# A change to a kernel

A Trainium2 kernel in Tile. Each change is traced through the code before it is run; then its result is given, and at the end why.

## The inputs

From the reference program:

~~~python
D_MODEL = 1024
BATCH = 1
SEQ = 256
DEPTH = 2
CTX_LEN = 256
GRID_W = 64
EPS = 1e-6
ADA_CHUNKS = 9
D_FF = 2816
FFN_RESIDUAL_WEIGHT = 0.5
D_MIX = D_MODEL
MLA_HEADS = 8
NOPE_DIM = 64
ROPE_DIM = 32
AXIS_DIM = ROPE_DIM // 2
QK_HEAD_DIM = NOPE_DIM + ROPE_DIM
V_HEAD_DIM = 64
Q_LORA = 384
KV_LORA = 256
ATT_WIDTH = MLA_HEADS * V_HEAD_DIM
ROPE_BASE = 10000.0
Q_BLOCK = 128
SG_GROUPS = 4
SG_GROUP_DIM = 64
SG_WIDTH = SG_GROUPS * SG_GROUP_DIM
CHUNK = 128
CONV_WIDTH = 256
CONV_K = 3
OFF_KV = Q_LORA
OFF_KPE = OFF_KV + KV_LORA
OFF_SG = OFF_KPE + ROPE_DIM
OFF_CONV = OFF_SG + 2 * SG_WIDTH
MIX_IN_DIM = OFF_CONV + 3 * CONV_WIDTH
kernel_name = 'hybrid_mla_sgu_shortconv_macaron_dit'
_drawn_inputs = setup_inputs
def setup_inputs(seed: int = 0) -> dict:
    key = jax.random.key(seed)
    ks = iter(jax.random.split(key, 40))
    def nrm(shape, scale):
        return jax.random.normal(next(ks), shape, jnp.float32) * scale
    def gain(shape):
        return 1.0 + nrm(shape, 0.02)
    L, D = DEPTH, D_MODEL
    return {
        'x': nrm((BATCH, SEQ, D), 1.0),
        'c': nrm((BATCH, D), 1.0),
        'ctx': nrm((BATCH, CTX_LEN, D), 1.0),
        'c_ctx': nrm((D,), 1.0),
        'w_ada': nrm((L, D, ADA_CHUNKS * D), 0.5 * D ** -0.5),
        'b_ada': nrm((L, ADA_CHUNKS * D), 0.02),
        'g_ffn1': gain((L, D)),
        'w_ffn1_in': nrm((L, D, 2 * D_FF), D ** -0.5),
        'w_ffn1_out': nrm((L, D_FF, D), D_FF ** -0.5),
        'g_mix': gain((L, D)),
        'w_mix_in': nrm((L, D, MIX_IN_DIM), D ** -0.5),
        'g_q_lat': gain((L, Q_LORA)),
        'w_q_up': nrm((L, Q_LORA, MLA_HEADS * QK_HEAD_DIM), Q_LORA ** -0.5),
        'g_kv_lat': gain((L, KV_LORA)),
        'w_kv_up': nrm((L, KV_LORA, MLA_HEADS * (NOPE_DIM + V_HEAD_DIM)), KV_LORA ** -0.5),
        'g_q_head': gain((L, QK_HEAD_DIM)),
        'g_k_head': gain((L, QK_HEAD_DIM)),
        'g_sgu': gain((L, SG_GROUPS, SG_GROUP_DIM)),
        'w_spatial': nrm((L, SG_GROUPS, CHUNK, CHUNK), CHUNK ** -0.5),
        'b_spatial': 1.0 + nrm((L, SG_GROUPS, CHUNK), 0.02),
        'w_conv': nrm((L, CONV_K, CONV_WIDTH), CONV_K ** -0.5),
        'g_out': gain((L, D_MIX)),
        'w_mix_out': nrm((L, D_MIX, D), D_MIX ** -0.5),
        'g_ffn2': gain((L, D)),
        'w_ffn2_in': nrm((L, D, 2 * D_FF), D ** -0.5),
        'w_ffn2_out': nrm((L, D_FF, D), D_FF ** -0.5),
    }
def setup_inputs(seed=0):
    import zlib
    import numpy as np
    out = dict(_drawn_inputs(seed))
    spreads = {}
    factors = {'g_ffn1': 8.0,
     'g_mix': 5.738,
     'g_q_lat': 8.0,
     'g_kv_lat': 8.0,
     'g_q_head': 8.0,
     'g_k_head': 8.0,
     'g_sgu': 64.0,
     'b_spatial': 64.0,
     'g_out': 26.887,
     'g_ffn2': 8.0}
    for name, (base, spread) in spreads.items():
        noise = np.random.default_rng([zlib.crc32(name.encode()), seed]).standard_normal(out[name].shape)
        drawn = base * np.exp(spread * noise) if base else spread * noise
        out[name] = __import__('jax').numpy.asarray(drawn.astype(out[name].dtype))
    for name, factor in factors.items():
        out[name] = (out[name] * factor).astype(out[name].dtype)
    return out
~~~

## The kernel

This version passes the check below. Parts that the changes do not touch are left out, as marked.

~~~python
from contextlib import ExitStack
import concourse.bass as bass
import concourse.tile as tile
from concourse import mybir
from concourse._compat import with_exitstack
from concourse.masks import make_identity
F32 = mybir.dt.float32
F32R = mybir.dt.float32r
AF = mybir.ActivationFunctionType
ALU = mybir.AluOpType
AX = mybir.AxisListType
PSUM = bass.MemoryType.PSUM
L = 2
D = 1024
DK = 8
NLAT = 256
NTOK = 512
DFF = 2816
NPAIR = 22
EPS = 1e-6
H = 8
NOPE = 64
ROPE = 32
QK = 96
VD = 64
QL = 384
KVL = 256
QSCALE = QK ** -0.5
LAT = slice(0, 256)
CTX = slice(256, 512)
RAWB = 6
RAWN = 1024
SUBB = 5
SUBN = 1024
VECS = [("b_ada", 72), ("g_ffn1", 8), ("g_mix", 8), ("g_ffn2", 8), ("g_q_lat", 3), ("g_kv_lat", 2),
        ("g_out", 8), ("w_conv", 6), ("gqn", 1), ("gkn", 1), ("b_sp", 4)]
VOFF = {}
# ... lines 38 to 41 left out
NVEC = _o
ROWS = [("gq_pe", 32), ("gq_pp", 32), ("gk_pe", 32), ("gk_pp", 32), ("g_sgu", 256)]
ROFF = {}
# ... lines 45 to 48 left out
NROW = _o
SPARE = "spare"
class Weights:
# ... lines 52 to 54 left out
        self.subs = []
# ... lines 56 to 78 left out
    def pump(self, preps=None):
        nc = self.nc
        go = True
        left = preps if preps is not None else (0 if self.hold else 1 << 30)
        while go:
            go = False
            while self.dma_i < len(self.raws) and self.dma_i < self.raw_pref + RAWB:
                raw = self.raws[self.dma_i]
                t = self.pool.tile([128, RAWN], F32, tag="raw", name="raw", bufs=RAWB)
                nc.sync.dma_start(out=t[:, 0:raw["n"]], in_=raw["ap"])
                self.raw_t[self.dma_i] = t
                self.dma_i += 1
                go = True
            while left > 0 and self.prep_i < len(self.subs) and self.prep_i < self.sub_pref + SUBB:
                if self.subs[self.prep_i] is None:
                    self.sub_t[self.prep_i] = self._parts(F32)
                    self.prep_i += 1
                    left -= 1
                    continue
                r, (off, n, gains) = self.subs[self.prep_i]
                if r >= self.dma_i:
                    break
                left -= 1
                eng = nc.gpsimd if self.low == "g" or (self.low == "a" and self.prep_i % 2) else nc.vector
                t = self.raw_t[r]
                hi, lo = self._parts()
                step = n // len(gains)
                for i, g in enumerate(gains):
                    a, b = i * step, (i + 1) * step
                    src = t[:, off + a:off + b]
                    if g is None:
                        nc.scalar.activation(hi[:, a:b], src, AF.Copy)
                        eng.tensor_tensor(lo[:, a:b], src, hi[:, a:b].bitcast(F32), ALU.subtract)
                    else:
                        nc.scalar.activation(hi[:, a:b], src, AF.Copy, scale=g())
                        nc.vector.scalar_tensor_tensor(
                            lo[:, a:b], src, g(), hi[:, a:b].bitcast(F32), ALU.mult, ALU.subtract)
                self.sub_t[self.prep_i] = (hi, lo)
                self.prep_i += 1
                self.raw_left[r] -= 1
                if self.raw_left[r] == 0:
                    self._raw_done(r)
                go = True
    def _parts(self, dt=F32R):
        return [self.pool.tile([128, SUBN], dt, tag=t, name=t, bufs=SUBB) for t in ("whi", "wlo")]
    def _raw_done(self, r):
        self.raw_fin[r] = True
        while self.raw_pref < len(self.raws) and self.raw_fin[self.raw_pref]:
            self.raw_pref += 1
    def take(self):
        self.pump()
        i = self.use_i
        self.use_i += 1
        if i not in self.sub_t:
            self.pump(i + 1 - self.prep_i)
        assert i in self.sub_t, f"weight {i} of {len(self.subs)} is not prepared"
        hi, lo = self.sub_t.pop(i)
        return i, hi, lo
    def done(self, i):
        self.sub_fin[i] = True
        while self.sub_pref < len(self.subs) and self.sub_fin[self.sub_pref]:
            self.sub_pref += 1
        self.pump()
    def take_raw(self):
        self.pump()
        r = self.adas[self.ada_i]
        self.ada_i += 1
        assert r in self.raw_t, f"raw {r} is not loaded"
        return r, self.raw_t[r]
    def done_raw(self, r):
        self._raw_done(r)
        self.pump()
@with_exitstack
def hybrid_trunk_kernel(ctx: ExitStack, tc: tile.TileContext, io: dict, out: bass.AP):
    nc = tc.nc
    PE, ACT, DVE, SP = nc.tensor, nc.scalar, nc.vector, nc.sync
    cp = ctx.enter_context(tc.tile_pool(name="const", bufs=1))
    wp = ctx.enter_context(tc.tile_pool(name="w", bufs=1))
    hp = ctx.enter_context(tc.tile_pool(name="h", bufs=1))
    xp = ctx.enter_context(tc.tile_pool(name="x", bufs=1))
    tp = ctx.enter_context(tc.tile_pool(name="t", bufs=1))
    ps = ctx.enter_context(tc.tile_pool(name="ps", bufs=1, space=PSUM))
    ident = cp.tile([128, 128], F32, name="ident")
    ones = cp.tile([128, 128], F32, name="ones")
    epsc = cp.tile([128, 1], F32, name="epsc")
    scr = cp.tile([128, 1], F32, name="scr")
    cs = cp.tile([128, DK, 32], F32, name="cs")
    craw = cp.tile([128, DK, 2], F32, name="craw")
    vec = cp.tile([128, L, NVEC], F32, name="vec")
    trig = cp.tile([128, 2, 2, 32], F32, name="trig")
    mods = cp.tile([128, L, 9, DK, 2], F32, name="mods")
    amod = cp.tile([128, L, 3, DK, 2], F32, name="amod")
    qtab = cp.tile([128, 2, 2, 32], F32, name="qtab")
    ktab = cp.tile([128, 2, 2, 32], F32, name="ktab")
    gqk = cp.tile([128, 1], F32, name="gqk")
    h = hp.tile([128, DK, NTOK], F32, name="h")
    def vcol(l, name, j=0, n=1):
        o, _ = VOFF[name]
        return vec[:, l, o + j:o + j + n]
    def rowv(l, name):
        o, n = ROFF[name]
        return st["row"][:, o:o + n]
    def mm_bank():
        return ps.tile([128, 512], F32, tag="mm", name="mm", bufs=6)
    def tr_bank():
        return mm_bank()
    def sm_bank():
        return ps.tile([128, 512], F32, tag="sm", name="sm", bufs=2)
    def temp(n, tag, bufs=2, dt=F32):
        return tp.tile([128, n], dt, tag=tag, name=tag, bufs=bufs)
    def new_scratch():
        t = tp.tile([128, 4, 256], F32, tag="scratch", name="scratch", bufs=1)
        st["scr"], st["scr_u"], st["scr_d"] = t, 0, 0
        return t
    def scr_u():
        st["scr_u"] ^= 1
        return st["scr"][:, st["scr_u"]]
    def scr_d():
        st["scr_d"] ^= 1
        return st["scr"][:, 2 + st["scr_d"]]
    def preload(func):
        ACT.activation(scr, ones[:, 0:1], func)
    st = {}
    def wspec(ap, n, subs, gains=None):
        off, out_ = 0, []
        for i, m in enumerate(subs):
            out_.append({"ap": ap[:, off:off + m], "n": m, "subs": [(0, m, [None] if gains is None else gains[i])]})
            off += m
        assert off == n
        return out_
    jobs = []
    def job(fn, specs=(), ada=False, lead=2):
        flat = []
        for x in specs:
            flat += x if isinstance(x, list) else [x]
        jobs.append((fn, flat, ada, lead))
    pend = []
    def ada_tile(l, c, t):
        half, part = divmod(t, 4)
        def fn(W):
            r, raw = W.take_raw()
            if part == 0:
                st["ada"] = new_scratch()
            acc = st["ada"][:, :, :].rearrange("p (s q) n -> p s (q n)", s=2)
            for kk in range(2):
                k = 2 * part + kk
                src = raw[:, 512 * kk:512 * kk + 512]
                for s in range(2):
                    cv = cs[:, k, s:s + 1]
                    if k == 0:
                        DVE.tensor_scalar(acc[:, s], src, cv, None, ALU.mult)
                    else:
                        DVE.scalar_tensor_tensor(acc[:, s], src, cv, acc[:, s], ALU.mult, ALU.add)
            W.done_raw(r)
            if part == 3:
                a = st["ada"]
                pend.append([2, lambda: ada_sum(l, c, half, a)])
        return fn
    def ada_sum(l, c, half, acc):
        bank = sm_bank()
        for g in range(4):
            PE.matmul(bank[32 * g:32 * g + 32, 0:256], lhsT=ones[:, 0:32], rhs=acc[:, g], start=True, stop=True,
                      skip_group_check=True)
        sb = temp(512, "sa", 2)
        ACT.activation(sb[:, 0:256], bank[:, 0:256], AF.Copy)
        pend.append([1, lambda: ada_finish(l, c, half, sb)])
    def ada_finish(l, c, half, sb):
        trb = sm_bank()
        for e in range(2):
            PE.transpose(trb[:, 128 * e:128 * e + 128], sb[:, 128 * e:128 * e + 128], ident)
        v = trb[:, 0:256].rearrange("p (e s q m) -> p s q e m", e=2, s=2, q=2)[:, :, :, :, 0]
        ks = slice(4 * half, 4 * half + 4)
        m = mods[:, l, c, ks]
        o, _ = VOFF["b_ada"]
        bias = vec[:, l, o + 8 * c + 4 * half:o + 8 * c + 4 * half + 4].rearrange("p (q e) -> p q e", q=2)
        bias = bias.unsqueeze(1).broadcast_to([128, 2, 2, 2])
        DVE.tensor_tensor(m.rearrange("p (q e) s -> p s q e", q=2), v, bias, ALU.add)
        if c in (1, 4, 7):
            i = c // 3
            g = vcol(l, ("g_ffn1", "g_mix", "g_ffn2")[i], 4 * half, 4).unsqueeze(2).broadcast_to([128, 4, 2])
            DVE.scalar_tensor_tensor(amod[:, l, i, ks], m, 1.0, g, ALU.add, ALU.mult)
        if c in (2, 8):
            DVE.tensor_scalar(m, m, 0.5, None, ALU.mult)
    def ada_spec(l, c, t):
        return {"ap": io["w_ada"][9 * l + c - 2, :, 1024 * t:1024 * t + 1024], "n": 1024, "subs": []}
    ada_queue = []
    def ada_job(lead=4):
        if ada_queue:
            l, c, t = ada_queue.pop(0)
            job(ada_tile(l, c, t), [ada_spec(l, c, t)], ada=True, lead=lead)
    def stats(acc, sl, n):
        fin = stats_a(acc, sl, n)
        return fin()
    def stats_a(acc, sl, n):
        bank = sm_bank()
        nt = (sl.stop - sl.start) // 128
        for i in range(nt):
            PE.matmul(bank[:, i:i + 1], lhsT=acc[:, sl.start + 128 * i:sl.start + 128 * i + 128],
                      rhs=ones[:, 0:1], start=True, stop=True)
        m = temp(2, "st_m", 4)
        r = temp(2, "st_r", 4)
        DVE.tensor_scalar(m, bank[:, 0:nt], 1.0 / n, EPS, ALU.mult, ALU.add)
        ACT.activation(m, m, AF.Sqrt)
        def fin():
            DVE.reciprocal(r, m)
            dg = scr_d()
            for i in range(nt):
                DVE.tensor_scalar(dg[:, 128 * i:128 * i + 128], ident, r[:, i:i + 1], None, ALU.mult)
            return dg
        return fin
    def bcast(dg):
        bank = sm_bank()
        PE.matmul(bank[:, 0:256], lhsT=ones, rhs=dg, start=True, stop=True)
        return bank
    def split_norm(src, dst_h, dst_l, rb, a, b=None, eng=None):
        eng = eng or DVE
        u = scr_u()
        DVE.scalar_tensor_tensor(u, src, a, rb, ALU.mult, ALU.mult)
        if b is None:
            ACT.activation(dst_h, u, AF.Copy)
            return lambda: eng.tensor_tensor(dst_l, u, dst_h.bitcast(F32), ALU.subtract)
        ACT.activation(dst_h, u, AF.Identity, bias=b)
        return lambda: eng.scalar_tensor_tensor(dst_l, u, b, dst_h.bitcast(F32), ALU.add, ALU.subtract)
    st["xh"] = xp.tile([128, DK, NTOK], F32R, name="xh")
    st["xl"] = xp.tile([128, DK, NTOK], F32R, name="xl")
    def mod_chunk(l, i, k, half, rb):
        s = 0 if half is LAT else 1
        return split_norm(h[:, k, half], st["xh"][:, k, half], st["xl"][:, k, half], rb,
                          amod[:, l, i, k, s:s + 1], mods[:, l, 3 * i, k, s:s + 1])
    def staggered(makers):
        last = None
        for m in makers:
            nxt = m()
            if last:
                last()
            last = nxt
            yield
        last()
        yield
    def mm3(bank, wh, wl, xh, xl, first, last):
        PE.matmul(bank, lhsT=wh, rhs=xh, start=first, stop=False)
        PE.matmul(bank, lhsT=wh, rhs=xl, start=False, stop=False)
        PE.matmul(bank, lhsT=wl, rhs=xh, start=False, stop=last)
    def mm3x(bank, xh, xl, wh, wl, first, last):
        PE.matmul(bank, lhsT=xh, rhs=wh, start=first, stop=False)
        PE.matmul(bank, lhsT=xh, rhs=wl, start=False, stop=False)
        PE.matmul(bank, lhsT=xl, rhs=wh, start=False, stop=last)
    def resid(l, gc, j, bank, half, first, last_use=False):
        s = 0 if half is LAT else 1
        w = slice(0, 256)
        src = bank[:, half] if bank.shape[1] == 512 and not isinstance(bank, tuple) else bank
        DVE.scalar_tensor_tensor(h[:, j, half], src, mods[:, l, gc, j, s:s + 1], h[:, j, half], ALU.mult, ALU.add)
        if last_use:
            return
        acc = st["acc"]
        if first:
            ACT.activation(acc[:, half], h[:, j, half], AF.Square)
        else:
            sq = temp(256, "sq", 2)
            ACT.activation(sq, h[:, j, half], AF.Square)
            DVE.tensor_tensor(acc[:, half], acc[:, half], sq, ALU.add)
    def new_acc():
        st["acc"] = tp.tile([128, NTOK], F32, tag="acc", name="acc", bufs=1)
    def chain(l, i, half):
        fin = stats_a(st["acc"], half, D)
        yield
        dg = fin()
        yield
        rb = bcast(dg)[:, 0:256]
        yield
        yield from staggered([lambda k=k: mod_chunk(l, i, k, half, rb) for k in range(DK)])
    def step(gen, n=1):
        for _ in range(n):
            if next(gen, "end") == "end":
                return
    def finish(gen):
        for _ in gen:
            pass
    def ffn(l, which, ntok, tail, first=None):
# ... lines 358 to 360 left out
        def in_spec(m):
            return wspec(wi[l, m], 2048, [1024, 1024])
        def half_mm(bank, sub, sl):
            _, wh, wl = sub
            for k in range(DK):
                mm3(bank[:, sl], wh[:, 128 * k:128 * k + 128], wl[:, 128 * k:128 * k + 128],
                    st["xh"][:, k, sl], st["xl"][:, k, sl], k == 0, k == DK - 1)
        def evac(m, ba, bb):
            n = ntok
            sa = temp(512, "sa", 2)
            ACT.activation(sa[:, 0:n], ba[:, 0:n], AF.Silu)
            DVE.tensor_tensor(sa[:, 0:n], sa[:, 0:n], bb[:, 0:n], ALU.mult)
            ACT.activation(st["gh"][:, m, 0:n], sa[:, 0:n], AF.Copy)
            DVE.tensor_tensor(st["gl"][:, m, 0:n], sa[:, 0:n], st["gh"][:, m, 0:n].bitcast(F32), ALU.subtract)
        def start(W):
            st["gpool"] = ExitStack()
            gp = st["gpool"].enter_context(tc.tile_pool(name=f"g{l}{which}", bufs=1))
            st["gh"] = gp.tile([128, NPAIR, ntok], F32R, name="gh")
            st["gl"] = gp.tile([128, NPAIR, ntok], F32R, name="gl")
        job(start)
        def first_two(W):
            c, cc = st.pop("lat_chain"), st.pop("ctx_chain")
            a0, b0, a1 = W.take(), W.take(), W.take()
            banks = [mm_bank() for _ in range(4)]
            def kmm(ks, sl):
                for k in ks:
                    for bank, (_, wh, wl) in zip(banks, (a0, b0, a1)):
                        mm3(bank[:, sl], wh[:, 128 * k:128 * k + 128], wl[:, 128 * k:128 * k + 128],
                            st["xh"][:, k, sl], st["xl"][:, k, sl], k == 0, k == DK - 1)
            step(c, 2)
            kmm((0, 1), LAT)
            step(cc)
            step(c)
            step(cc)
            step(c)
            kmm((2, 3), LAT)
            step(cc)
            preload(AF.Silu)
            finish(c)
            kmm((4, 5, 6, 7), LAT)
            W.pump(1)
            step(cc, 2)
            b1 = W.take()
            half_mm(banks[3], b1, LAT)
            finish(cc)
            W.hold = False
            half_mm(banks[0], a0, CTX)
            W.done(a0[0])
            half_mm(banks[1], b0, CTX)
            evac(0, banks[0], banks[1])
            W.done(b0[0])
            half_mm(banks[2], a1, CTX)
            W.done(a1[0])
            half_mm(banks[3], b1, CTX)
            evac(1, banks[2], banks[3])
            W.done(b1[0])
            W.low = "v"
        def first_one(W):
            c = st.pop("lat_chain")
            a0, b0 = W.take(), W.take()
            ba, bb = mm_bank(), mm_bank()
            preload(AF.Silu)
            sl = slice(0, ntok)
            step(c)
            for k in range(DK):
                step(c)
                for bank, (_, wh, wl) in ((ba, a0), (bb, b0)):
                    mm3(bank[:, sl], wh[:, 128 * k:128 * k + 128], wl[:, 128 * k:128 * k + 128],
                        st["xh"][:, k, sl], st["xl"][:, k, sl], k == 0, k == DK - 1)
            finish(c)
            W.hold = False
            evac(0, ba, bb)
            W.done(a0[0])
            W.done(b0[0])
            W.low = "a"
        def pair_a(W):
            st["ba"] = mm_bank()
            a = W.take()
            half_mm(st["ba"], a, slice(0, ntok))
            W.done(a[0])
        def pair_b(m):
            def fn(W):
                ba, bb = st["ba"], mm_bank()
                b = W.take()
                half_mm(bb, b, slice(0, ntok))
                W.done(b[0])
                evac(m, ba, bb)
            return fn
        if first is not None:
# ... lines 450 to 462 left out
        def out_spec(j):
            return wspec(wo[l, j], 2816, [1024, 1024, 768])
        def out_mm(bank, sub, k0, nk, sl, dst=None):
            _, wh, wl = sub
            dst = sl if dst is None else dst
            for kk in range(nk):
                k = k0 + kk
                mm3(bank[:, dst], wh[:, 128 * kk:128 * kk + 128], wl[:, 128 * kk:128 * kk + 128],
                    st["gh"][:, k, sl], st["gl"][:, k, sl], k == 0, k == NPAIR - 1)
# ... lines 472 to 491 left out
        def out_last(W):
# ... lines 493 to 497 left out
            parts = ((0, 8), (8, 8), (16, 6))
            for s, (k0, nk) in zip(subs, parts):
                out_mm(bl, s, k0, nk, LAT)
            resid(l, gc, j, bl, LAT, False)
            def work(i):
                out_mm(bc, subs[i], *parts[i], CTX)
                W.done(subs[i][0])
            tail(W, work, lambda: resid(l, gc, j, bc, CTX, False))
        for j in range(DK - 1 if both else DK):
            for i in range(3):
# ... lines 508 to 512 left out
        def end(W):
            st.pop("gpool").close()
        job(end)
    def boundary(l, i):
        def tail(W, work, res_ctx):
            new_scratch()
            c = chain(l, i, LAT)
            work(0)
            step(c)
            W.pump(1)
            step(c)
            work(1)
            step(c)
            W.pump(1)
            step(c, 2)
            work(2)
            res_ctx()
            W.pump(1)
            st["lat_chain"] = c
            st["ctx_chain"] = chain(l, i, CTX)
        return tail
    def mixing(l):
        full = l == 0
        nq = 4 if full else 2
        NQ = nq * 128
        P = {}
        def open_pools(W):
            P["es"] = ExitStack()
            P["per"] = P["es"].enter_context(tc.tile_pool(name=f"per{l}", bufs=1))
            P["es1"] = ExitStack()
            P["p1"] = P["es1"].enter_context(tc.tile_pool(name=f"pa{l}", bufs=1))
            per, p1 = P["per"], P["p1"]
            P["q_tok"] = per.tile([128, nq, H, QK], F32, name="q_tok")
            P["k_tok"] = per.tile([128, 4, H, QK], F32, name="k_tok")
            P["v"] = per.tile([128, 4, 512], F32, name="v")
            P["rqs"] = per.tile([128, nq, H], F32, name="rqs")
            st["row"] = per.tile([128, NROW], F32, name="row")
            SP.dma_start(out=st["row"], in_=io["row"][:, l])
            P["kvh"] = per.tile([128, 2, NTOK], F32R, name="kvh")
            P["kvl"] = per.tile([128, 2, NTOK], F32R, name="kvl")
            P["qlh"] = p1.tile([128, 3, NQ], F32R, name="qlh")
            P["qll"] = p1.tile([128, 3, NQ], F32R, name="qll")
            P["ltn"] = P["k_tok"][:, :, :, :].rearrange("p t h d -> p (t h d)")
            P["nltn"] = 0
            P["kpe"] = p1.tile([128, 4, ROPE], F32, name="kpe")
            P["guv"] = P["q_tok"][:, :, :, :].rearrange("p t h d -> p (t h d)")[:, 0:512 * nq] \
                .rearrange("p (t n) -> p t n", t=nq)
            P["vnh"] = p1.tile([128, nq, 256], F32R, name="vnh")
            P["vnl"] = p1.tile([128, nq, 256], F32R, name="vnl")
            P["stok"] = P["guv"][:, :, 0:256]
            P["cvo"] = p1.tile([128, 2, NQ], F32, name="cvo")
        job(open_pools)
        def mt(n, tag, bufs=2):
            return P["p1"].tile([128, n], F32, tag=tag, name=tag, bufs=bufs)
        def tok_part(banks, subs, k0, n, tiles, W=None):
            for (i, wh, wl), nk in subs:
                for kk in range(nk):
                    k = k0 + kk
                    c = slice(n * kk, n * kk + n)
                    for bk, t in zip(banks, tiles):
                        ts_ = slice(128 * t, 128 * t + 128)
                        mm3x(bk[:, 0:n], st["xh"][:, k, ts_], st["xl"][:, k, ts_], wh[:, c], wl[:, c],
                             k == 0, k == DK - 1)
                k0 += nk
                if W is not None:
                    W.done(i)
        def tok_mm(subs, n, tiles, release, W):
            banks = [mm_bank() for _ in tiles]
            tok_part(banks, subs, 0, n, tiles, W if release else None)
            return banks
        def rstd_of(ssq, n, w, tag):
            m = temp(w, tag + "m", 2)
            r = temp(w, tag + "r", 2)
            DVE.tensor_scalar(m, ssq, 1.0 / n, EPS, ALU.mult, ALU.add)
            ACT.activation(m, m, AF.Sqrt)
            DVE.reciprocal(r, m)
            return r
        def lat_evac(banks, n, name, kpe_tiles=None):
            ssq = temp(2, "ssq", 2)
            for i, bk in enumerate(banks):
                jk = temp(512, "sa", 2)
                ACT.activation(jk[:, 0:n], bk[:, 0:n], AF.Square, accum_out=ssq[:, i:i + 1])
# ... lines 595 to 604 left out
        def lat_tr(names, nk, dh, dl, gain):
            src = sum([P.pop(n) for n in names], [])
            n = 128 * len(src)
            for k in range(nk):
                bk = tr_bank()
                for t, o in enumerate(src):
                    PE.transpose(bk[:, 128 * t:128 * t + 128], o[:, 128 * k:128 * k + 128], ident)
                g = vcol(l, gain, k)
                ACT.activation(dh[:, k], bk[:, 0:n], AF.Copy, scale=g)
                DVE.scalar_tensor_tensor(dl[:, k], bk[:, 0:n], g, dh[:, k].bitcast(F32), ALU.mult, ALU.subtract)
        def kv_tr():
            lat_tr(("kvn0", "kvn1"), 2, P["kvh"], P["kvl"], "g_kv_lat")
        def q_tr():
            lat_tr(("qn0", "qn1")[0:nq // 2], 3, P["qlh"], P["qll"], "g_q_lat")
        kv_spec = [wspec(io["w_kv"][l][:, 0:1728], 1728, [864, 864]), wspec(io["w_kv"][l][:, 1728:2304], 576, [576])]
        q_spec = [wspec(io["w_q"][l][:, 0:1536], 1536, [768, 768]), wspec(io["w_q"][l][:, 1536:3072], 1536, [768, 768])]
        def kv_lat(W):
            c, cc = st.pop("lat_chain"), st.pop("ctx_chain")
            P["kvs"] = list(zip([W.take(), W.take(), W.take()], (3, 3, 2)))
            step(c, 3)
            b = [mm_bank(), mm_bank()]
            tok_part(b, P["kvs"][0:1], 0, 288, (0, 1))
            step(cc)
            step(c)
            step(cc)
            step(c, 1)
            tok_part(b, P["kvs"][1:2], 3, 288, (0, 1))
            step(cc)
            finish(c)
            tok_part(b, P["kvs"][2:3], 6, 288, (0, 1))
            W.pump(2)
            step(cc, 3)
            qs = P["qs"] = [(W.take(), 2) for _ in range(2)]
            qb = P["qb"] = [mm_bank(), mm_bank()]
            tok_part(qb, qs, 0, 384, (0, 1))
            finish(cc)
            W.hold = False
            lat_evac(b, 256, "kvn0", (0, 1))
        job(kv_lat, kv_spec + q_spec[0:1])
        def kv_ctx(W):
            b = tok_mm(P["kvs"], 288, (2, 3), True, W)
            lat_evac(b, 256, "kvn1", (2, 3))
            q2 = [(W.take(), 2) for _ in range(2)]
            P["qs"] += q2
            tok_part(P["qb"], q2, 4, 384, (0, 1))
            lat_evac(P["qb"], 384, "qn0")
            if not full:
                for (i, _, _), _ in P["qs"]:
                    W.done(i)
                preload(AF.Gelu_apprx_tanh)
        job(kv_ctx, q_spec[1:2])
        if full:
            def q_ctx(W):
                b = tok_mm(P["qs"], 384, (2, 3), True, W)
                lat_evac(b, 384, "qn1")
                kv_tr()
                preload(AF.Gelu_apprx_tanh)
            job(q_ctx)
        def k_prep(W):
# ... lines 664 to 670 left out
            P["pss"] = per_t = P["per"].tile([128, 4], F32, name="pss")
# ... lines 672 to 674 left out
            kr = P["kr"] = P["p1"].tile([128, 4, ROPE], F32, name="kr")
# ... lines 676 to 686 left out
        uv_spec = [wspec(io["w_uv"][l][:, 2048 * i:2048 * i + 2048], 2048, [1024, 1024]) for i in range(2)]
        def uv_evac(banks, tiles):
            for bk, t in zip(banks, tiles):
                ACT.activation(P["guv"][:, t], bk, AF.Gelu_apprx_tanh)
        def v_norm(tiles):
            for t in tiles:
                v = P["guv"][:, t, 256:512]
# ... lines 694 to 705 left out
        def uv_lat(W):
            P["uvs"] = [(W.take(), 2) for _ in range(4)]
            b = tok_mm(P["uvs"], 512, (0, 1), not full, W)
            uv_evac(b, (0, 1))
            if not full:
                kv_tr()
                q_tr()
                preload(AF.Sqrt)
                v_norm((0, 1))
        job(uv_lat, uv_spec)
        if full:
            def uv_ctx(W):
                b = tok_mm(P["uvs"], 512, (2, 3), True, W)
                uv_evac(b, (2, 3))
                q_tr()
                preload(AF.Sqrt)
                v_norm((0, 1, 2, 3))
            job(uv_ctx)
        def conv_block(i):
            blk, kind = divmod(i, 3)
            def fn(W):
# ... lines 727 to 737 left out
                elif kind == 1:
                    z = P["z"] = P["p1"].tile([128, 2, 258], F32, tag="z", name="z", bufs=1)
# ... lines 740 to 786 left out
        def y_sg(W):
            yh, yl = st["xh"], st["xl"]
            for c in range(2):
                bk = tr_bank()
                for t in range(nq):
                    PE.transpose(bk[:, 128 * t:128 * t + 128], P["stok"][:, t, 128 * c:128 * c + 128], ident)
                g = vcol(l, "g_out", 4 + c)
                ACT.activation(yh[:, 4 + c, 0:NQ], bk[:, 0:NQ], AF.Copy, scale=g)
                DVE.scalar_tensor_tensor(yl[:, 4 + c, 0:NQ], bk[:, 0:NQ], g, yh[:, 4 + c, 0:NQ].bitcast(F32),
                                         ALU.mult, ALU.subtract)
        def halves():
            return (LAT, CTX) if full else (LAT,)
        def y_cv_stats(W):
            new_scratch()
            P["cdg"] = [stats(P["cacc"], s, 256) for s in halves()]
        def y_cv(W):
            yh, yl = st["xh"], st["xl"]
            for s, dg in zip(halves(), P["cdg"]):
                rb = bcast(dg)
                finish(staggered([lambda c=c: split_norm(P["cvo"][:, c, s], yh[:, 6 + c, s], yl[:, 6 + c, s],
                                                         rb[:, 0:256], vcol(l, "g_out", 6 + c), eng=nc.gpsimd if c else None)
                                  for c in range(2)]))
# ... lines 809 to 811 left out
        def k_up(W):
# ... lines 813 to 815 left out
            for t in range(4):
# ... lines 817 to 827 left out
                ACT.activation(m, m, AF.Sqrt, bias=epsc)
                def fin(t=t, bk=bk, m=m, r=r):
                    DVE.reciprocal(r, m)
                    kt = P["k_tok"][:, t]
                    rb = r[:, :].unsqueeze(2)
                    DVE.tensor_tensor(kt[:, :, 0:NOPE], bk[:, :].rearrange("p (h d) -> p h d", h=H),
                                      rb.broadcast_to([128, H, NOPE]), ALU.mult)
                    nc.gpsimd.tensor_tensor(kt[:, :, NOPE:QK], P["kr"][:, t].unsqueeze(1).broadcast_to([128, H, ROPE]),
                                            rb.broadcast_to([128, H, ROPE]), ALU.mult)
# ... lines 837 to 850 left out
                def evac(t=t, bk=bk):
                    if t % 2:
                        DVE.tensor_copy(P["v"][:, t], bk)
                    else:
                        ACT.activation(P["v"][:, t], bk, AF.Copy)
# ... lines 856 to 858 left out
        def q_up(W):
            subs = [W.take() for _ in range(3)]
            last = None
            for t in range(nq):
# ... lines 863 to 884 left out
                G = nc.gpsimd
# ... lines 886 to 895 left out
                else:
                    G.tensor_tensor(pe, pe, rowv(l, "gq_pe").unsqueeze(1).broadcast_to([128, H, ROPE]), ALU.mult)
                def fin(t=t, m=m, r=r):
                    DVE.reciprocal(r, m)
                    DVE.tensor_scalar(P["rqs"][:, t], r, QSCALE, None, ALU.mult)
# ... lines 901 to 910 left out
        def close_p1(W):
            P.pop("es1").close()
            P["es2"] = ExitStack()
            P["p2"] = P["es2"].enter_context(tc.tile_pool(name=f"pb{l}", bufs=1))
            P["at"] = P["p2"].tile([128, 4, NQ], F32, name="at")
            new_acc()
            P["aacc"] = st["acc"][:, 0:NQ]
        job(close_p1)
        def A(n):
            p2 = P["p2"]
            res, highs, lows = [], [], []
            for nm, src, nt in (("q", P["q_tok"], nq), ("k", P["k_tok"], 4)):
# ... lines 923 to 926 left out
                th = p2.tile([128, 512], F32R, tag=nm + "Th", name=nm + "Th", bufs=2)
                tl = p2.tile([128, 512], F32R, tag=nm + "Tl", name=nm + "Tl", bufs=2)
# ... lines 929 to 940 left out
        def B(n, lows):
# ... lines 942 to 959 left out
            def bias(s):
                DVE.scalar_tensor_tensor(nb[:, s:s + 2], mx[:, s:s + 2], -1.0, P["rqs"][:, s:s + 2, n],
                                         ALU.mult, ALU.mult)
# ... lines 963 to 969 left out
            def exps(s):
                nk = 512 if s == 0 else 256
                for i in range(2):
                    p = p2.tile([128, nk], F32, tag=f"p{s}{i}", name=f"p{s}", bufs=2)
                    ACT.activation(p, views[s][i], AF.Exp, bias=nb[:, s + i:s + i + 1],
                                   scale=P["rqs"][:, s + i, n:n + 1], accum_out=sm[:, s + i:s + i + 1])
                    probs.append(p)
            def norm(s):
                nk = 512 if s == 0 else 256
                DVE.reciprocal(rs[:, s:s + 2], sm[:, s:s + 2])
                for i in range(2):
                    nc.gpsimd.tensor_tensor(probs[s + i], probs[s + i], rs[:, s + i:s + i + 1].broadcast_to([128, nk]),
                                            ALU.mult)
# ... lines 983 to 988 left out
        def C(n):
# ... lines 990 to 992 left out
            for gi, (s, k0) in enumerate(groups):
# ... lines 994 to 999 left out
                if n % 3 < 2:
                    ph = P["p2"].tile([128, 512], F32, tag=f"pt{n % 3}{gi}", name="pt", bufs=1)
# ... lines 1002 to 1020 left out
            def evac():
                DVE.tensor_copy(P["at"][:, j, qs], bk[:, 0:256])
            def squares():
                if j == 0:
                    ACT.activation(P["aacc"][:, qs], P["at"][:, 0, qs], AF.Square)
                else:
                    sq = temp(256, "sq", 2)
                    ACT.activation(sq, P["at"][:, j, qs], AF.Square)
                    nc.gpsimd.tensor_tensor(P["aacc"][:, qs], P["aacc"][:, qs], sq, ALU.add)
            return evac, squares
        def att(i):
            def fn(W):
# ... lines 1033 to 1074 left out
                if i == H + 3:
                    if full:
                        P["late"][0].extend(Dv((i - 5) // 2, 2, sm_bank()))
                    for f in P.pop("late")[0]:
                        f()
                    W.done(P.pop("spare")[0])
            return fn
        def mo_spec(j):
            return [wspec(io["w_mo"][l, j], 1024, [1024])]
        def mo_mm(bank, sub, ks, sl, first, last):
            _, wh, wl = sub
            for k in ks:
                mm3(bank[:, sl], wh[:, 128 * k:128 * k + 128], wl[:, 128 * k:128 * k + 128],
                    st["xh"][:, k, sl], st["xl"][:, k, sl], first and k == ks[0], last and k == ks[-1])
        SC, AT = (4, 5, 6, 7), (0, 1, 2, 3)
        sl = slice(0, NQ)
        def mo_begin():
            j = len(P["mo"]) - 1
            P["mob"].append(mm_bank())
            mo_mm(P["mob"][j], P["mo"][j], SC, sl, True, False)
        P["mob"], P["mo"] = [], []
        for i in range(H + 4):
            job(att(i), vu_spec + [SPARE] if i == 0 else mo_spec(i - H - 1) if i > H else [])
        def mo_head(W):
            yh, yl = st["xh"], st["xl"]
            subs, banks = P["mo"], P["mob"]
            new_scratch()
            dgs = [stats(P["aacc"], s, 512) for s in halves()]
            rbs = [bcast(dg) for dg in dgs]
            finish(staggered([lambda c=c, s=s, rb=rb: split_norm(
                P["at"][:, c, s], yh[:, c, s], yl[:, c, s], rb[:, 0:256], vcol(l, "g_out", c), eng=nc.gpsimd if c % 2 else None)
                for c in range(4) for s, rb in zip(halves(), rbs)]))
            new_acc()
            for j in range(3):
                W.hold = False
                mo_mm(banks[j], subs[j], AT, sl, False, True)
                W.done(subs[j][0])
                for s in halves():
                    resid(l, 5, j, banks[j], s, j == 0)
        job(mo_head)
        def mo_block(j):
            def fn(W):
                s = W.take()
                bank = mm_bank()
                mo_mm(bank, s, SC + AT, sl, True, True)
                W.done(s[0])
                for hf in halves():
                    resid(l, 5, j, bank, hf, False)
            return fn
        for j in range(3, 6):
            job(mo_block(j), mo_spec(j))
        def mo_last(W):
            subs = [W.take(), W.take()]
            W.hold = True
            W.low = "g"
            for s, j in zip(subs, (6, 7)):
                bl = mm_bank()
                mo_mm(bl, s, SC + AT, LAT, True, True)
                resid(l, 5, j, bl, LAT, False)
            if full:
                bc = [mm_bank(), mm_bank()]
                def work(i):
                    if i == 0:
                        mo_mm(bc[0], subs[0], SC + AT, CTX, True, True)
                        W.done(subs[0][0])
                        resid(l, 5, 6, bc[0], CTX, False)
                    elif i == 1:
                        mo_mm(bc[1], subs[1], SC, CTX, True, False)
                    else:
                        mo_mm(bc[1], subs[1], AT, CTX, False, True)
                        W.done(subs[1][0])
                boundary(l, 2)(W, work, lambda: resid(l, 5, 7, bc[1], CTX, False))
            else:
                W.done(subs[0][0])
                W.done(subs[1][0])
                new_scratch()
                c = chain(l, 2, LAT)
                step(c, 3)
                st["lat_chain"] = c
            P.pop("es2").close()
            P.pop("es").close()
        job(mo_last, mo_spec(6) + mo_spec(7))
    def ada0_spec(j):
        return [{"ap": io["w_ada0"][j][:, 1024 * i:1024 * i + 1024], "n": 1024, "subs": []} for i in range(2)]
    def init(W):
# ... lines 1160 to 1162 left out
        SP.dma_start(out=vec, in_=io["vec"])
        W.hold = True
        W.pump()
        DVE.memset(ones, 1.0)
        make_identity(nc, ident)
        DVE.memset(cs, 0.0)
# ... lines 1169 to 1174 left out
        acc = st["acc"]
        new_scratch()
        with tc.tile_pool(name="ini", bufs=1) as ip:
            sq = ip.tile([128, DK, 512], F32, name="sqi")
# ... lines 1179 to 1182 left out
        bank = mm_bank()
        for i in range(40):
            PE.matmul(bank[:, 128 * (i % 4):128 * (i % 4) + 128], lhsT=ones, rhs=ones, start=True, stop=True)
        bank = sm_bank()
# ... lines 1187 to 1207 left out
        def ada0(W, j):
            bank = sm_bank()
            for rnd in range(2):
                r, raw = W.take_raw()
                rv = raw[:, :].rearrange("p (k n) -> p k n", k=4)
                for g in range(4):
                    PE.matmul(bank[32 * g:32 * g + 32, 0:256], lhsT=cs[:, 4 * rnd + g, :], rhs=rv[:, g, :],
                              start=(rnd == 0), stop=(rnd == 1), skip_group_check=True)
                W.done_raw(r)
            sb = temp(512, "sa", 2)[:, 0:256]
            ACT.activation(sb, bank[:, 0:256], AF.Copy)
            return sb
        def ada0_fin(j, sb):
            trb = sm_bank()
            for e in range(2):
                PE.transpose(trb[:, 128 * e:128 * e + 128], sb[:, 128 * e:128 * e + 128], ident)
            v = trb[:, 0:256].rearrange("p (e g m) -> p e m g", e=2, g=4)
            m = mods[:, 0, 0:2, j]
            o, _ = VOFF["b_ada"]
            bias = vec[:, 0, o:o + 16].rearrange("p (c j) -> p c j", c=2)[:, :, j:j + 1].broadcast_to([128, 2, 2])
            DVE.tensor_reduce(m, v[:, :, 0:2, :], AX.X, ALU.add)
            DVE.tensor_tensor(m, m, bias, ALU.add)
            g = vcol(0, "g_ffn1", j).broadcast_to([128, 2])
            DVE.scalar_tensor_tensor(amod[:, 0, 0, j], mods[:, 0, 1, j], 1.0, g, ALU.add, ALU.mult)
# ... lines 1232 to 1240 left out
            def mm_k(i, k):
                _, wh, wl = subs[i]
                mm3(banks[i], wh[:, 128 * k:128 * k + 128], wl[:, 128 * k:128 * k + 128],
                    st["xh"][:, k], st["xl"][:, k], k == 0, k == DK - 1)
            def chunk(k):
                ada0_fin(k, sbs.pop(k))
                finish(staggered([lambda s=s: mod_chunk(0, 0, k, s, rbs[:, s]) for s in (LAT, CTX)]))
# ... lines 1248 to 1312 left out
    with tc.manual_schedule():
        W = Weights(nc, wp, raws)
        for fn, _, ada, _ in jobs:
# ... lines 1316 to 1325 left out
def _layout(i):
# ... lines 1327 to 1329 left out
    def cols(v):
        v = v.reshape(L, -1, 128)
        return np.transpose(v, (2, 0, 1))
    def blocks(w, n):
        a, kk, nn = w.shape
        return np.transpose(w.reshape(a, kk // 128, 128, nn // n, n), (0, 3, 2, 1, 4))
    def flat(w):
        a, kk, nn = w.shape
        return np.transpose(w.reshape(a, kk // 128, 128, nn), (0, 2, 1, 3)).reshape(a, 128, -1)
# ... lines 1339 to 1343 left out
    first = blocks(f["w_ada"][:, :, 0:2048], 128)[0].reshape(2, DK, 128, DK, 128)
# ... lines 1345 to 1374 left out
    def swap(g):
        return g.reshape(L, 2, 2, 8)[:, :, ::-1, :].reshape(L, ROPE)
# ... lines 1377 to 1384 left out
    sign = np.tile(np.repeat(np.array([-1.0, 1.0], np.float32), 8), 2)
# ... lines 1386 to 1388 left out
def kernel(**inputs):
# ... lines 1390 to 1396 left out
    for name, a in _layout(inputs).items():
        arrays[f"in_{name}"] = a
        aps[name] = nc.dram_tensor(f"in_{name}", a.shape, _mybir.dt.from_np(a.dtype), kind="ExternalInput").ap()
    out = nc.dram_tensor("out_0", (128, DK, NLAT), F32, kind="ExternalOutput").ap()
# ... lines 1401 to 1406 left out
~~~

## The check

Each version is built for the chip and then run in the instruction-level simulator with its race detector on. The run must end, and the outputs must be finite and agree with the reference within bounds. A version can fail by a data race, a semaphore race, a deadlock, NaN or inf, wrong values, a read of memory that it has not written, or a refusal by the build. The simulator fills memory that was never written with NaN and refuses most reads of bytes that still belong to an earlier tile. Tile gives a tile its slot at its first write; tiles of one tag take their slots in the order in which the code first writes them, while other ready work may be reordered; a deadlock over slots is found when the kernel is built.

## Change 1, to the kernel above

~~~diff
--- before.py
+++ after.py
@@ -266,11 +266,12 @@
         if ada_queue:
             l, c, t = ada_queue.pop(0)
             job(ada_tile(l, c, t), [ada_spec(l, c, t)], ada=True, lead=lead)
-    def stats(acc, sl, n):
-        fin = stats_a(acc, sl, n)
+    def stats(acc, sl, n, fills=0):
+        fin = stats_a(acc, sl, n, fills)
         return fin()
-    def stats_a(acc, sl, n):
+    def stats_a(acc, sl, n, fills=0):
         bank = sm_bank()
+        fill(bank, fills)
         nt = (sl.stop - sl.start) // 128
         for i in range(nt):
             PE.matmul(bank[:, i:i + 1], lhsT=acc[:, sl.start + 128 * i:sl.start + 128 * i + 128],
@@ -286,8 +287,12 @@
                 DVE.tensor_scalar(dg[:, 128 * i:128 * i + 128], ident, r[:, i:i + 1], None, ALU.mult)
             return dg
         return fin
-    def bcast(dg):
+    def fill(bank, n, c=384):
+        for _ in range(n):
+            PE.matmul(bank[:, c:c + 128], lhsT=ones, rhs=ones, start=False, stop=True, skip_group_check=True)
+    def bcast(dg, fills=0):
         bank = sm_bank()
+        fill(bank, fills)
         PE.matmul(bank[:, 0:256], lhsT=ones, rhs=dg, start=True, stop=True)
         return bank
     def split_norm(src, dst_h, dst_l, rb, a, b=None, eng=None):
@@ -339,12 +344,12 @@
             DVE.tensor_tensor(acc[:, half], acc[:, half], sq, ALU.add)
     def new_acc():
         st["acc"] = tp.tile([128, NTOK], F32, tag="acc", name="acc", bufs=1)
-    def chain(l, i, half):
-        fin = stats_a(st["acc"], half, D)
+    def chain(l, i, half, fills=(0, 0)):
+        fin = stats_a(st["acc"], half, D, fills[0])
         yield
         dg = fin()
         yield
-        rb = bcast(dg)[:, 0:256]
+        rb = bcast(dg, fills[1])[:, 0:256]
         yield
         yield from staggered([lambda k=k: mod_chunk(l, i, k, half, rb) for k in range(DK)])
     def step(gen, n=1):
@@ -382,18 +387,19 @@
             c, cc = st.pop("lat_chain"), st.pop("ctx_chain")
             a0, b0, a1 = W.take(), W.take(), W.take()
             banks = [mm_bank() for _ in range(4)]
-            def kmm(ks, sl):
+            def kmm(ks, sl, fills=0):
                 for k in ks:
+                    fill(banks[3], fills)
                     for bank, (_, wh, wl) in zip(banks, (a0, b0, a1)):
                         mm3(bank[:, sl], wh[:, 128 * k:128 * k + 128], wl[:, 128 * k:128 * k + 128],
                             st["xh"][:, k, sl], st["xl"][:, k, sl], k == 0, k == DK - 1)
             step(c, 2)
-            kmm((0, 1), LAT)
+            kmm((0, 1), LAT, 2)
             step(cc)
             step(c)
             step(cc)
             step(c)
-            kmm((2, 3), LAT)
+            kmm((2, 3), LAT, 1)
             step(cc)
             preload(AF.Silu)
             finish(c)
@@ -424,6 +430,7 @@
             step(c)
             for k in range(DK):
                 step(c)
+                fill(bb, 2)
                 for bank, (_, wh, wl) in ((ba, a0), (bb, b0)):
                     mm3(bank[:, sl], wh[:, 128 * k:128 * k + 128], wl[:, 128 * k:128 * k + 128],
                         st["xh"][:, k, sl], st["xl"][:, k, sl], k == 0, k == DK - 1)
@@ -516,7 +523,7 @@
     def boundary(l, i):
         def tail(W, work, res_ctx):
             new_scratch()
-            c = chain(l, i, LAT)
+            c = chain(l, i, LAT, (0, 3 if i == 2 else 0))
             work(0)
             step(c)
             W.pump(1)
@@ -564,11 +571,12 @@
         job(open_pools)
         def mt(n, tag, bufs=2):
             return P["p1"].tile([128, n], F32, tag=tag, name=tag, bufs=bufs)
-        def tok_part(banks, subs, k0, n, tiles, W=None):
+        def tok_part(banks, subs, k0, n, tiles, W=None, fills=0):
             for (i, wh, wl), nk in subs:
                 for kk in range(nk):
                     k = k0 + kk
                     c = slice(n * kk, n * kk + n)
+                    fill(banks[0], fills)
                     for bk, t in zip(banks, tiles):
                         ts_ = slice(128 * t, 128 * t + 128)
                         mm3x(bk[:, 0:n], st["xh"][:, k, ts_], st["xl"][:, k, ts_], wh[:, c], wl[:, c],
@@ -623,12 +631,12 @@
             P["kvs"] = list(zip([W.take(), W.take(), W.take()], (3, 3, 2)))
             step(c, 3)
             b = [mm_bank(), mm_bank()]
-            tok_part(b, P["kvs"][0:1], 0, 288, (0, 1))
+            tok_part(b, P["kvs"][0:1], 0, 288, (0, 1), fills=3)
             step(cc)
             step(c)
             step(cc)
             step(c, 1)
-            tok_part(b, P["kvs"][1:2], 3, 288, (0, 1))
+            tok_part(b, P["kvs"][1:2], 3, 288, (0, 1), fills=1)
             step(cc)
             finish(c)
             tok_part(b, P["kvs"][2:3], 6, 288, (0, 1))
@@ -1081,9 +1089,11 @@
             return fn
         def mo_spec(j):
             return [wspec(io["w_mo"][l, j], 1024, [1024])]
-        def mo_mm(bank, sub, ks, sl, first, last):
+        def mo_mm(bank, sub, ks, sl, first, last, fills=None):
             _, wh, wl = sub
             for k in ks:
+                if fills:
+                    fill(fills, 4 if k == ks[0] else 2)
                 mm3(bank[:, sl], wh[:, 128 * k:128 * k + 128], wl[:, 128 * k:128 * k + 128],
                     st["xh"][:, k, sl], st["xl"][:, k, sl], first and k == ks[0], last and k == ks[-1])
         SC, AT = (4, 5, 6, 7), (0, 1, 2, 3)
@@ -1099,15 +1109,16 @@
             yh, yl = st["xh"], st["xl"]
             subs, banks = P["mo"], P["mob"]
             new_scratch()
-            dgs = [stats(P["aacc"], s, 512) for s in halves()]
-            rbs = [bcast(dg) for dg in dgs]
+            dgs = [stats(P["aacc"], s, 512, 4) for s in halves()]
+            rbs = [bcast(dg, 3) for dg in dgs]
             finish(staggered([lambda c=c, s=s, rb=rb: split_norm(
                 P["at"][:, c, s], yh[:, c, s], yl[:, c, s], rb[:, 0:256], vcol(l, "g_out", c), eng=nc.gpsimd if c % 2 else None)
                 for c in range(4) for s, rb in zip(halves(), rbs)]))
             new_acc()
+            spare = mm_bank()
             for j in range(3):
                 W.hold = False
-                mo_mm(banks[j], subs[j], AT, sl, False, True)
+                mo_mm(banks[j], subs[j], AT, sl, False, True, spare if j == 0 else None)
                 W.done(subs[j][0])
                 for s in halves():
                     resid(l, 5, j, banks[j], s, j == 0)
@@ -1148,7 +1159,7 @@
                 W.done(subs[0][0])
                 W.done(subs[1][0])
                 new_scratch()
-                c = chain(l, 2, LAT)
+                c = chain(l, 2, LAT, (5, 5))
                 step(c, 3)
                 st["lat_chain"] = c
             P.pop("es2").close()
~~~

### Trace

1. The hunks in order.
- `stats`/`stats_a`: take `fills`, and call `fill(bank, fills)` on the fresh `sm` bank before the column sums.
- `fill`: n fp32 matmuls of `ones` by `ones` into `bank[:, 384:512]`, `start=False, stop=True, skip_group_check=True`. `bcast` calls it first.
- `chain`: passes two counts.
- `first_two`/`kmm`: 2, then 1 fills per k into `banks[3]`.
- `first_one`: 2 per k into `bb`.
- `boundary`: 3 in `bcast` for i == 2.
- `tok_part`: fills `banks[0]`, 3 and 1 per k in `kv_lat`.
- `mo_mm`: fills an optional bank, 4 then 2.
- `mo_head`: stats 4, bcast 3, and a new `mm` tile `spare`.
- `mo_last`, not full: (5, 5).

2. Operands and names. `ones` is `[128, 128]` F32 in SBUF, written by `DVE.memset(ones, 1.0)` in `init`, ahead of any filled call. The output is 128 fp32 columns, 512 bytes, at bytes 1536 to 2047 of a 2 KiB bank, so it stays in one bank. All 128 partitions are covered. `fill` is bound when the kernel function runs, before any job is called, so its textual place after `stats_a` is harmless. The new `fills` parameters default to 0 or None, so other calls keep their old effect. `if fills:` on a tile object is an ordinary truth test; the class is not printed, but nothing indicates that it gives a false value.

3. Does a fill destroy an open sum? The Trainium skill's PSUM page states that a matmul with `first_mm` clears bits, over the whole bank in the quadrants it writes, and that one without it adds or overwrites per column. Every fill has `start=False`, so it clears nothing and touches only columns 384..511. In `kv_lat`, b[0] holds columns 0..287: at k=0 there are 3 fills, then `mm3x` with `start=True`, which clears the bank's bits; at k=1 the fills overwrite 384..511 and set bits there, while 0..287 keep their bits and add. At k=3..5 one fill each does the same; k=6,7 have none. The 0..287 sum is intact, since 288 <= 384.

4. `first_one`: `ntok` is the latent width, 256, so `bb[:, 0:256]` is used and 384..511 is free. At k=0 the fill precedes `start=True`; at k=4 and k=7 the fill only adds 128 per matmul to unused columns. `evac` reads `ba[:, 0:n]` and `bb[:, 0:n]`, n=256. No filled column is consumed.

5. `first_two` is the case where the filled columns are used later: does residue reach the CTX half of `banks[3]`? `zip(banks, (a0, b0, a1))` stops at three, so in `kmm` `banks[3]` gets fills only: 2 each at k=0,1 and 1 each at k=2,3. `half_mm(banks[3], b1, LAT)` begins with `start=True` on 0..255 and clears all bits of the bank. `half_mm(banks[3], b1, CTX)` begins with `start=True` on 256..511, which overwrites the fill results. `evac(1, ...)` then reads correct data. Does that second start harm LAT? LAT is complete by then.

6. `stats_a` and `bcast`: fills write 384..511; sums use columns 0..1 or 0..255, each with `start=True`. Readers take `bank[:, 0:nt]` and `[:, 0:256]`. In `mo_head`, two stats with 4 fills and two broadcasts with 3 give the same `dg` and `rb`.

7. What does the first fill on a recycled bank meet? On `sm`, the printed uses begin matmuls with `start=True`, clearing the bank's bits, and then write low columns; a later fill finds bits at 384..511 clear and overwrites. Even after an earlier filled tile, the closing `start=True` cleared them. On `mm` banks this differs: a 512-token tile leaves bits set at 384..511, so the first fill of `banks[3]`, b[0], `bb` or `spare` may add 128 to the old tile's residue. That is an accumulation onto bytes not written under the new tile.

8. Step 7 leaves a question: is such an add counted as a refused read? The fill names the bank only as its output, and no instruction takes columns 384..511 as an input before a `start=True` overwrites them. The residue is finite, being earlier matmul output, so the sum stays finite too. The rule concerns reads; whether the simulator applies it to the accumulate inside a matmul cannot be settled from the printed lines. This remains the main doubt, and it would be outcome G.

9. Races and bank conflicts. All fills run on TensorE, where matmuls complete in program order. While `kmm`, `tok_part` and `first_one` fill, no VectorE or ScalarE instruction reads the filled bank: `lat_evac(b, ...)`, `evac` and the norms come after the last fill on that tile. Reuse against the previous tile's readers is a tile dependency at the new first write, and the waits come from Tile. All fills in one instruction stream use full-height operands, so there are no differing row tiles.

10. Slots. The `mm` tag has 6. In `first_two`, `banks[3]` is now first written before `banks[0..2]`, so four slots are needed at once instead of three at first. The earlier holders in `mo_last` are `bl` twice and `bc` twice; their `resid` reads are all emitted before `first_two`, none waiting on later PE work. Four of six is available.

In `mo_head`, `P["mob"]` holds three and `spare` is a fourth; it is released after its last fill, 4+2+2+2 = 10 matmuls. `mo_block(3)` and (4) make six; (5) may need the first `mob` slot, whose last reader `resid(l, 5, 0, ...)` is already queued. Attention banks from `att` are partly left out, but their reads feed `P["at"]` and so precede these. A tile that is written and never read already occurs: the 40 matmuls in `init`.

11. `sm` has 2 slots. Each fill sits directly before the matmul that previously made the first write, on the same in-order queue, so PE waits for the same release at the same place. No cycle is added. In `mo_head` the stats banks are freed by `DVE.tensor_scalar` reads before the broadcasts need them.

12. SBUF does not grow, and no pool in PSUM gains a buffer: 6 + 2 banks remain 8. `skip_group_check=True` is already accepted on the ada matmuls.

13. Weighing: values, order and slots all close. The riskiest access is the first `start=False` fill of an `mm` bank whose bits an earlier tile set; its result is closed off by `half_mm`'s `k == 0` start in `first_two`, and is simply unread elsewhere. The expectation is a pass, with a refused stale accumulate as the runner-up.

Verdict before the run: it passes the check (chance of passing: 66 in 100).

### Result

The version read memory that it had not written, or went out of bounds.

~~~text
RuntimeError: Attempt to read data for psum tensor mm_3224 (id: 100) accessed memory that's potentially conflicting with
  - mm_2597 (line 182, id: 88)
~~~

## Trying a fix

Steps 7 and 8 found this fault: `mm_3224` (id 100) is the freshly filled tile, and `mm_2597` (id 88, line 182) is the earlier tile whose bytes the accumulate read. A repair needs `start=True` on every fill into a bank without an open sum.

~~~diff
--- before.py
+++ after.py
@@ -288,7 +288,7 @@
             return dg
         return fin
-    def fill(bank, n, c=384):
+    def fill(bank, n, c=384, start=True):
         for _ in range(n):
-            PE.matmul(bank[:, c:c + 128], lhsT=ones, rhs=ones, start=False, stop=True, skip_group_check=True)
+            PE.matmul(bank[:, c:c + 128], lhsT=ones, rhs=ones, start=start, stop=True, skip_group_check=True)
     def bcast(dg, fills=0):
         bank = sm_bank()
@@ -431,5 +431,5 @@
             for k in range(DK):
                 step(c)
-                fill(bb, 2)
+                fill(bb, 2, start=k == 0)
                 for bank, (_, wh, wl) in ((ba, a0), (bb, b0)):
                     mm3(bank[:, sl], wh[:, 128 * k:128 * k + 128], wl[:, 128 * k:128 * k + 128],
@@ -577,5 +577,5 @@
                     k = k0 + kk
                     c = slice(n * kk, n * kk + n)
-                    fill(banks[0], fills)
+                    fill(banks[0], fills, start=k == 0)
                     for bk, t in zip(banks, tiles):
                         ts_ = slice(128 * t, 128 * t + 128)
~~~

Fills on fresh banks now overwrite columns 384 to 511, so no stale byte is added to. In `tok_part` and `first_one` only k == 0 starts; later fills keep `start=False`, spare the open sum and meet bytes their own tile wrote. The other fills precede any sum in their bank, so clearing bits harms nothing. Tile counts stay the same. What remains is a hidden second fault. Chance of passing: 88 in 100.

The patched version passed the check.

The pass confirms that a first fill with `start=True` removes the refused read; the patched version was not run on a chip. The patch cures the fault and gives up no fill. "every fill into a bank without an open sum" is too wide: only the first fill on a tile whose inherited bits may be set needs it. No run tests the `sm`, `banks[3]`, `bb` and `spare` fills alone.

## Why change 1 failed

The deciding rule starts on the Trainium skill's PSUM page: a matmul without `first_mm` adds where the written-bit is set and overwrites where it is clear; the simulator takes such an add as a read of its destination, as the printed message shows.

Before the change, the printed sums on these banks opened with `start=True`, so they took nothing over from an earlier tile.

A chip would likely not be harmed (not run): 384..511 is either unread or overwritten by the `CTX` start in `first_two`.

The trace in hindsight. Step 8 left open what the printed rules already pointed to, and step 13 built the forecast on it. Step 8 named the bank "only as its output", but to the simulator an accumulating matmul is itself a reader of its destination. The check's refusal of a read of an earlier tile's bytes, with `start=False` in `fill` and the rule cited in step 3, pointed to the failure before the run. That the residue is finite and unused does not matter to an ownership check.

Step 3 is also loose: at k=1 only the first of the three fills overwrites; the other two, and every fill at k=2..5, add on the tile's own bytes. Its finding that the open sum survives holds, and the patched version relies on it for k above 0. Step 7's account of the `sm` banks agrees with the printed matmuls, but what the left-out `Dv` writes into the `sm_bank()` tile that `att` hands it is not shown.

To carry over. When a matmul with `start=False` becomes the first write to a new PSUM tile, treat its output as a read, and ask whether the written-bits on those columns in the quadrants it writes are known to be clear: earlier use of that bank, or the state before the kernel, may have left them set. Before switching it to `start=True`, check that no other sum is open in that bank in those quadrants.
